# A change to a kernel

A Trainium2 kernel in raw Bass. Each change is traced through the code before it is run; then its result is given, and at the end why.

## The inputs

From the reference program:

~~~python
D_MODEL = 1024
BATCH = 1
SEQ = 256
DEPTH = 2
DEC_BATCH = 1
DEC_SEQ = 64
PAST_LEN = 256
CHUNK = 64
Q_BLOCK = 128
EPS = 1e-6
NEG_INF = -1e30
H_A = 4
DK_A = 32
DV_A = 64
GLA_RANK = 16
GLA_TAU = 16.0
H_D = 4
DK_D = 64
DV_D = 128
H_R = 4
DK_R = 64
DV_R = 64
ROPE_BASE = 10000.0
D_FF = 2816
W_GLA = H_A * DV_A
W_DIFF = H_D * DV_D
W_RET = H_R * DV_R
D_MIX = W_GLA + W_DIFF + W_RET
IN_SPLITS = (GLA_RANK, H_A * DK_A, H_A * DK_A, W_GLA, W_GLA,
             2 * H_D * DK_D, 2 * H_D * DK_D, W_DIFF,
             H_R * DK_R, H_R * DK_R, W_RET, W_RET)
D_IN = 3344
kernel_name = 'hymba_gla_diff_retention_macaron_step'
_drawn_inputs = setup_inputs
def setup_inputs(seed: int = 0) -> dict:
    key = jax.random.key(seed)
    ks = jax.random.split(key, 24)
    f32 = jnp.float32
    def nrm(k, shape, scale):
        return jax.random.normal(k, shape, f32) * scale
    def gain(k, shape):
        return 1.0 + 0.05 * jax.random.normal(k, shape, f32)
    return {
        'x_prompt': nrm(ks[0], (BATCH, SEQ, D_MODEL), 1.0),
        'x_sample': nrm(ks[1], (DEC_BATCH, DEC_SEQ, D_MODEL), 1.0),
        'cache_diff_k': nrm(ks[2], (DEPTH, DEC_BATCH, PAST_LEN, H_D, 2 * DK_D), 1.0),
        'cache_diff_v': nrm(ks[3], (DEPTH, DEC_BATCH, PAST_LEN, H_D, DV_D), 1.0),
        'state_gla': nrm(ks[4], (DEPTH, DEC_BATCH, H_A, DK_A, DV_A), 1.0),
        'state_ret': nrm(ks[5], (DEPTH, DEC_BATCH, H_R, DK_R, DV_R), 1.0),
        'ffn1_norm_pre': gain(ks[6], (DEPTH, D_MODEL)),
        'ffn1_w_up': nrm(ks[7], (DEPTH, D_MODEL, 2 * D_FF), D_MODEL ** -0.5),
        'ffn1_w_down': nrm(ks[8], (DEPTH, D_FF, D_MODEL), D_FF ** -0.5),
        'ffn1_norm_post': gain(ks[9], (DEPTH, D_MODEL)),
        'mix_norm_pre': gain(ks[10], (DEPTH, D_MODEL)),
        'w_in': nrm(ks[11], (DEPTH, D_MODEL, D_IN), D_MODEL ** -0.5),
        'w_gla_a2': nrm(ks[12], (DEPTH, GLA_RANK, H_A * DK_A), GLA_RANK ** -0.5),
        'b_gla_a': nrm(ks[13], (DEPTH, H_A * DK_A), 0.1),
        'gla_norm': gain(ks[14], (DEPTH, H_A, DV_A)),
        'diff_lambda': nrm(ks[15], (DEPTH, 4, DK_D), 0.1),
        'diff_subln': gain(ks[16], (DEPTH, DV_D)),
        'ret_norm': gain(ks[17], (DEPTH, H_R, DV_R)),
        'w_out': nrm(ks[18], (DEPTH, D_MIX, D_MODEL), D_MIX ** -0.5),
        'mix_norm_post': gain(ks[19], (DEPTH, D_MODEL)),
        'ffn2_norm_pre': gain(ks[20], (DEPTH, D_MODEL)),
        'ffn2_w_up': nrm(ks[21], (DEPTH, D_MODEL, 2 * D_FF), D_MODEL ** -0.5),
        'ffn2_w_down': nrm(ks[22], (DEPTH, D_FF, D_MODEL), D_FF ** -0.5),
        'ffn2_norm_post': gain(ks[23], (DEPTH, D_MODEL)),
    }
def setup_inputs(seed=0):
    import zlib
    import numpy as np
    out = dict(_drawn_inputs(seed))
    spreads = {}
    factors = {'diff_lambda': 3.473}
    for name, (base, spread) in spreads.items():
        noise = np.random.default_rng([zlib.crc32(name.encode()), seed]).standard_normal(out[name].shape)
        drawn = base * np.exp(spread * noise) if base else spread * noise
        out[name] = jnp.asarray(drawn.astype(out[name].dtype))
    for name, factor in factors.items():
        out[name] = (out[name] * factor).astype(out[name].dtype)
    return out
~~~

## The kernel

This version passes the check below. Parts that the changes do not touch are left out, as marked.

~~~python
from contextlib import ExitStack
import numpy as np
import concourse.bass as bass
from concourse import mybir
F32 = mybir.dt.float32
F32R = mybir.dt.float32r
U8 = mybir.dt.uint8
ACT = mybir.ActivationFunctionType
ALU = mybir.AluOpType
AX = mybir.AxisListType
P = 128
DEPTH, D, D_FF, D_IN = 2, 1024, 2816, 3344
T_P, T_S, PAST = 256, 64, 256
T = T_P + T_S
KD = D // P
KF = D_FF // P
TOK = (0, 128, 192)
EPS = 1e-6
RANK, H, DK_A, DV_A, DK_D, DV_D, DK_R, DV_R = 16, 4, 32, 64, 64, 128, 64, 64
# ... lines 20 to 25 left out
N_UP, N_DOWN, N_MIX, N_OUT = 2 * KF, 3 * KD, 27, KD
U_F1, U_MIX = 0, N_UP + N_DOWN
U_OUT = U_MIX + N_MIX
U_F2 = U_OUT + N_OUT
UNITS = U_F2 + N_UP + N_DOWN
SLOTS = 6
X_IN_BANK = (4, 5, 7)
X_BANK, Y_BANK = (0, 1, 4, 5, 7, 6), (0, 1, 4, 5, 7, 2)
G_F1, G_MIX = 0, KF + KD
G_OUT = G_MIX + N_MIX
G_F2 = G_OUT + N_OUT
GROUPS = G_F2 + KF + KD
GQ, GK, GV, RQ, RK, RV, GR, RG = 0, 1, 2, 4, 6, 8, 22, 24
# ... lines 39 to 41 left out
W_IN_TILE = (0, 1, 2, 3, 18, 19, 20, 21, 22, 23, 6, 10, 14, 7, 11, 15, 8, 12, 16, 9, 13, 17, 4, 5, 24, 25)
# ... lines 43 to 46 left out
LEVELS = (128, 64, 32, 16, 8, 4, 2, 1, 0)
SPLITS = DKK + DV + (GV, GV + 1, RV, RV + 1)
ATT = [(h, b) for h in range(H) for b in range(3)]
KEYS = (1, 2, 3)
# ... lines 51 to 88 left out
def milestones():
    pe, act, dve, pool = [], [], [], []
    for kind, *arg in SCHEDULE:
# ... lines 92 to 95 left out
        elif kind in ("tok", "ret_kt"):
# ... lines 97 to 117 left out
            dve += ["q_start", "k_end"]
        elif kind == "ketok":
            pe.append("ketok")
            act.append("ketok")
# ... lines 122 to 128 stand in the diff
            pe.append(f"ret_mu{n}")
            dve.append(f"ret_xc{n}")
        elif kind == "ret_dec":
            dve.append("ret_dec")
# ... lines 133 to 136 left out
        elif kind == "att_a":
            dve.append(f"att_a{n}")
        elif kind == "att_t":
            pe.append(f"att_t{n}")
            act.append(f"att_t{n}")
        elif kind == "att_o":
# ... lines 143 to 148 stand in the diff
            pe.append(f"ms_{n}")
        elif kind == "root":
            act.append(f"sqrt_{n}")
            dve.append(f"inv_{n}")
        elif kind == "gates":
            act.append("gates")
        elif kind == "spread":
            pe.append(f"spread{n}")
# ... lines 157 to 167 stand in the diff
        at[name] = (sum(x.shape[1] for x in parts), a.shape[1])
        parts.append(a.astype(np.float32))
    r = np.arange(P)
    add("ident", np.eye(P))
    add("ones", np.ones((P, 1)))
    add("eps", np.full((P, 1), EPS))
    lam = 0.8 - 0.6 * np.exp(-0.3 * np.arange(DEPTH))
# ... lines 175 to 191 stand in the diff
    for j in range(2):
        add(f"k_dec{j}", np.exp((last - loc)[None, :] * lg[2 * j + r // 64][:, None]))
    for j in range(2):
        add(f"q_dec{j}", np.exp((np.arange(T_S) + 1.0)[None, :] * lg[2 * j + r // 64][:, None]))
# ... lines 196 to 205 left out
    mean, pick = np.zeros((P, 8, 44)), np.zeros((P, 8, P))
    for q, (c, w) in ROW_AT.items():
        for h in range(w):
            rows = slice(h * P // w, (h + 1) * P // w)
            for g in (0, 32):
# ... lines 211 to 217 stand in the diff
        t = 64 * half[:, None] + np.arange(64)[None, :]
        s = r[:, None]
        m = (s // (2 * c) == t // (2 * c)) & (s % (2 * c) < c) & (t % (2 * c) >= c) if c else s == t
        m = np.concatenate([m, m & (half[:, None] == 1), m], axis=1)
        masks.append(m.reshape(P, -1, 2, c)[:, :, 1, :].reshape(P, -1) if c else m)
    return np.concatenate(parts, axis=1), at, np.concatenate(masks, axis=1).astype(np.uint8)
def build(nc, ins, outs, table_at):
    ctx = ExitStack()
    with ctx:
        def sb(name, shape, dt=F32):
            return ctx.enter_context(nc.sbuf_tensor(name, shape, dt))
        def sem(name):
            return ctx.enter_context(nc.semaphore(name))
        raw0 = (nc.sbuf_base + 31) // 32 * 32
        raw = [sb(f"raw{s}", [P, KD * P]) for s in range(SLOTS)]
        w_h = [sb(f"w_h{s}", [P, KD * P], F32R) for s in range(SLOTS)]
        w_l = [nc.alloc_sbuf_tensor_at(f"w_l{s}", [P, KD * P], F32R, offset=raw0 + s * 4 * KD * P) for s in range(SLOTS)]
# ... lines 235 to 241 stand in the diff
        pick = sb("pick", [P, 8, P], F32R)
        mask = sb("mask", [P, (6 + 2) * 96], U8)
        par = sb("par", [P, DEPTH, PARAMS])
        a2 = sb("a2", [P, DEPTH, P])
# ... lines 246 to 265 left out
        xn_h = place("xn_h", [P, KD, T], F32R)
        xn_l = place("xn_l", [P, KD, T], F32R)
# ... lines 268 to 295 left out
        probs_t = place("probs_t", [P, 3, P])
# ... lines 297 to 319 left out
        ps = ctx.enter_context(nc.psum_tensor("ps", [P, 8, 512], F32))
# ... lines 321 to 325 left out
        def slot(l, u):
            return (l * UNITS + u) % SLOTS
        def C(name):
            a, n = table_at[name]
            return const[:, a:a + n]
# ... lines 331 to 335 left out
        par_loaded, lam_loaded = sem("parameters_loaded"), sem("lambda_and_a2_loaded")
        tables_loaded = sem("tables_loaded")
        pick_loaded = sem("pick_loaded")
# ... lines 339 to 344 stand in the diff
        evac = sem("evac")
        x_new = sem("x_new")
        y_norm = sem("y_norm")
# ... lines 348 to 373 left out
        def mark(who, instruction, name):
            reached[who] = reached[who] % len(MILESTONES[who]) + 1
            assert place_of[who][name] == reached[who], (who, name, MILESTONES[who][reached[who] - 1])
            instruction.then_inc(mix[who], 1)
        def after(e, l, who, name):
            e.wait_ge(mix[who], l * len(MILESTONES[who]) + place_of[who][name])
        def then_pass(e):
# ... lines 381 to 386 stand in the diff
                sp.wait_ge(w_used, l * UNITS + u + 1)
                sp.dma_start(raw[s][:, 0:k * P].rearrange("p (k c) -> p k c", k=k), src).then_inc(raw_in[s], 16)
            def columns(w, l, c, r0=0, r1=D):
                return w[l, r0:r1, c].rearrange("(k p) c -> p k c", p=P)
            def up_pair(l, u0, w_up, q, i):
# ... lines 392 to 404 left out
            for k in range(KD):
# ... lines 406 to 410 left out
                sp.dma_start(raw[k // 2][:, k % 2 * 512:k % 2 * 512 + 512].rearrange("p (g c) -> p g c", g=2), rows[:, :, 0:2 * P]
                             ).then_inc(raw_in[k // 2] if k % 2 else raw_first[k // 2], 16)
            up_pair(0, U_F1, ins["ffn1_w_up"], 2, 0)
            sp.dma_start(const[:, P:FIRST], ins["tables"][:, P:FIRST]).then_inc(first_consts, 16)
            norms = ("ffn1_norm_post", "mix_norm_pre", "mix_norm_post", "ffn2_norm_pre", "ffn2_norm_post")
            for n, name in enumerate(norms):
                r = (n + 1) * DEPTH * KD
                sp.dma_start(par_in[r:r + DEPTH * KD, :], ins[name].rearrange("l (k p) -> (l k) p", p=P)).then_inc(par_loaded, 16)
            sp.dma_start(par_in[ROW_B:ROW_B + DEPTH, :], ins["b_gla_a"]).then_inc(par_loaded, 16)
            sp.dma_start(par_in[ROW_GLA:ROW_GLA + 2 * DEPTH, :], ins["gla_norm"].rearrange("l (j h) v -> (l j) (h v)", j=2)
                         ).then_inc(par_loaded, 16)
            sp.dma_start(par_in[ROW_ATT:ROW_ATT + DEPTH, :], ins["diff_subln"]).then_inc(par_loaded, 16)
            sp.dma_start(par_in[ROW_RET:ROW_RET + 2 * DEPTH, :], ins["ret_norm"].rearrange("l (j h) v -> (l j) (h v)", j=2)
# ... lines 424 to 437 stand in the diff
            for hf in range(2):
                r, c = half(0, hf)
                sp.wait_ge(y_rows, 2 * hf + 1)
                sp.dma_start(outs["y_prompt"][0, r * P:(r + 1) * P, c], x_out[:, r, c]).then_inc(y_stored, 16)
            for hf in range(2):
                r, c = half(2, hf)
                sp.wait_ge(y_last, hf + 1)
                sp.dma_start(outs["y_sample"][0, :, c], x_out[64:128, r, c]).then_inc(y_stored, 16)
# ... lines 446 to 452 left out
        def hi(act, l, u, i=0):
            if u >= UNITS:
                l, u = l + 1, u - UNITS
# ... lines 456 to 469 stand in the diff
                for k in range(1, KD):
                    pool.wait_ge(y_norm, (l * 3 + m) * KD + k + 1)
                    pool.tensor_tensor(x[:, k, :], x[:, k, :], y[:, k, :], ALU.add).then_inc(x_new, 1)
# ... lines 473 to 479 left out
            def dist(l, n):
                c = LEVELS[n]
                cols = slice(0, T_P if c >= 64 else T)
# ... lines 483 to 489 left out
            def qk(l, n):
                cols = slice(0, T_P if LEVELS[n] >= 64 else T)
# ... lines 492 to 497 left out
            pool.memset(a2[:, :, :], 0.0).then_inc(zeroed, 1)
            pool.memset(pick[:, :, :].bitcast(F32), 0.0).then_inc(zeroed, 1)
            for l in range(DEPTH):
                sum_x(l, 0)
                if l == 0:
                    for i in range(PIECES):
                        pool.wait_ge(w_used, SLOTS + 8 + 5 * i)
                        a, b = FIRST + i * (NCONST - FIRST) // PIECES, FIRST + (i + 1) * (NCONST - FIRST) // PIECES
                        pool.dma_start(const[:, a:b], ins["tables"][:, a:b]).then_inc(tables_loaded, 16)
                    pool.wait_ge(zeroed, 2)
                    pool.dma_start(pick[0:44, :, :].rearrange("p a b -> p (a b)"), ins["tables"][0:44, NCONST:]).then_inc(pick_loaded, 16)
                    pool.wait_ge(w_used, SLOTS + 8 + 5 * PIECES)
                    pool.dma_start(mask[:, :], ins["masks"]).then_inc(masks_loaded, 16)
                pool.wait_ge(w_used, SLOTS + l * UNITS + U_MIX)
# ... lines 512 to 524 left out
                for hh in range(2):
                    pool.dma_start(s0_r[64 * hh:64 * hh + 64, :, 64 * hh:64 * hh + 64],
                                   ins["state_ret"][l, 0].rearrange("(j h) d v -> h d j v", j=2)[hh]).then_inc(states_in, 16)
# ... lines 528 to 572 left out
            for hf in range(2):
                r, c = half(2, hf)
                pool.wait_ge(y_scaled, hf + 1)
                pool.tensor_tensor(x_out[:, r, c], x_out[:, r, c], x_in[:, r, c], ALU.add).then_inc(y_last, 1)
# ... lines 577 to 579 left out
        def _(pe):
            pe.sem_inc(w_used, SLOTS)
            def product(out, s, blk, xh, xl, first, last):
                w = slice(blk * P, blk * P + P)
# ... lines 584 to 589 stand in the diff
                    mm = product(ps[:, bank, 0:T], s, k, xh[:, k, :], xl[:, k, :], i == 0, i == KD - 1)
                if k1 == KD:
                    mm.then_inc(w_used, 1)
            def opening_step(l, u0, n, i, order=range(KD), xh=xn_h, xl=xn_l):
                pe.wait_ge(xn_lo, (l * 4 + n) * KD + i + 1)
# ... lines 595 to 601 stand in the diff
                for t in range(OPENING):
                    if t == OPENING - 1:
                        stat_x(l, m)
# ... lines 605 to 611 stand in the diff
            def stat_y(l, m):
                pe.wait_ge(y_acc, (l * 3 + m + 1) * (KD - 1) + 2)
                for i in range(3):
                    pe.matmul(ps_stat[:, i:i + 1], ssum[:, TOK[i]:TOK[i] + P], C("ones")[:, 0:1], start=i == 0, stop=False,
                              skip_group_check=True)
                pe.wait_ge(y_sq, (l * 3 + m + 1) * KD)
                for i in range(3):
                    mm = pe.matmul(ps_stat[:, i:i + 1], sq[1][:, TOK[i]:TOK[i] + P], C("ones")[:, 0:1], start=False, stop=True,
                                   skip_group_check=True)
# ... lines 621 to 630 left out
            def ffn(l, u0, g0, norm, n, m):
                def up_pair(i, q, free):
                    pe.wait_ge(w_lo, 6 * i + (l * UNITS + u0 + 2 * q + 2))
                    if free:
                        pe.wait_ge(evac, 3 * i + (l * GROUPS + g0 + q - 2))
# ... lines 636 to 646 left out
                def down_pair(i):
                    for b in range(2):
                        pe.wait_ge(evac, 2 * i + (l * GROUPS + g0 + KF + b - 1))
                        for t, (a, z_) in enumerate(THIRD):
                            u = u0 + N_UP + 3 * b + t
                            pe.wait_ge(w_lo, 6 * i + (l * UNITS + u + 1))
# ... lines 653 to 655 left out
                            mm.then_inc(w_used, 1)
# ... lines 657 to 659 left out
                if last:
                    pe.wait_ge(evac, l * GROUPS + g0 + KF)
# ... lines 662 to 664 left out
                if last:
                    pe.wait_ge(evac, l * GROUPS + g0 + KF + KD - 1)
                    pe.wait_ge(x_turned, 6)
                    turned(y, Y_BANK, 0, KD - 1, y_turn)
                    pe.wait_ge(evac, l * GROUPS + g0 + KF + KD)
# ... lines 670 to 691 left out
            def first_step(k):
                s = k // 2
                pe.wait_ge(w_hi if k % 2 else first_hi, s + 1)
# ... lines 695 to 697 left out
                pe.wait_ge(w_lo if k % 2 else first_lo, s + 1)
# ... lines 699 to 701 left out
                for t in range(OPENING):
                    mm = pe.matmul(ps[:, t, 0:T], w_h[s][:, first_block(t, k)], xn_l[:, k, :], start=False, stop=k == KD - 1)
                    if k == KD - 1:
                        mm.then_inc(w_used, 1)
            def first_opening():
# ... lines 707 to 713 left out
                pe.transpose(ps_m[:, 2, 0:2 * KD], par_in[0:2 * KD, :], C("ident")[0:2 * KD, 0:2 * KD]).then_inc(par_mm, 1)
# ... lines 715 to 723 left out
                pe.transpose(ps_m[:, 3, 0:ROWS], par_in[0:ROWS, :], C("ident")[0:ROWS, 0:ROWS]).then_inc(par_mm, 1)
# ... lines 725 to 737 left out
            def shared_free(l, kind, n=""):
                i = SHARED.index((kind, n))
                if i:
                    who, name = READER[SHARED[i - 1][0]]
                    after(pe, l, who, f"{name}{SHARED[i - 1][1]}")
                else:
                    pe.wait_ge(evac, l * GROUPS + G_MIX + OPENING)
            def mixer_step(l, kind, n):
                bank3 = ps[:, 3, :]
                if kind == "past":
                    pe.wait_ge(past_in, (l + 1) * 32)
                    pe.wait_ge(evac, l * GROUPS + G_MIX + OPENING + n + 1)
                    for h in range(H):
                        mm = pe.transpose(ps_m[:, n, h * P:(h + 1) * P], kc_raw[:, n, h * P:(h + 1) * P], C("ident"))
                    mark("pe", mm, f"kct{n}")
# ... lines 753 to 759 stand in the diff
                    shared_free(l, kind, n)
                    for i in range(3):
                        mm = pe.transpose(bank3[:, i * P:(i + 1) * P], z[:, PLACE[SPLITS[n]], TOK[i]:TOK[i] + P], C("ident"))
                    mark("pe", mm, f"tok{n}")
                elif kind == "level":
                    if n < 8:
                        after(pe, l, "pool", f"qk{n}")
                    if n:
# ... lines 768 to 774 stand in the diff
                        todo = [(0, 3, 0)]
                    elif n == 1:
                        todo = [(1, 0, 0), (0, 2, 0)]
# ... lines 778 to 794 left out
                elif kind == "gla_state":
# ... lines 796 to 799 left out
                    mark("pe", pe.matmul(ps[:, 4, 256:512], gk_tok[:, 2, :], gv_tok[:, 2, :], start=True, stop=True,
                                         skip_group_check=True), "gla_state")
                elif kind == "gla_o":
# ... lines 803 to 816 stand in the diff
                    shared_free(l, kind, n)
                    q, k = z[:, RQ + n, :], z[:, RK + n, :]
                    for at, w, si, ti, st in ((256, 256, 0, 0, True), (0, 128, P, P, False), (128, 128, TOK[2], TOK[2], False)):
                        for hh, bank in ((0, 3), (1, 7)):
                            r = half_rows(hh)
                            mm = pe.matmul(ps[:, bank, at:at + w], k[r, si:si + P], q[r, ti:ti + w], start=st, stop=at == 128,
                                           skip_group_check=True)
# ... lines 824 to 830 left out
                elif kind == "ret_state":
# ... lines 832 to 834 left out
                    for j in range(2):
                        c = slice(j * P, (j + 1) * P)
                        for i in range(2):
                            pe.matmul(bank3[:, 2 * j * P:(2 * j + 1) * P], rk_tok[:, i, c], rv_tok[:, i, c], start=i == 0, stop=i == 1,
                                      skip_group_check=True)
# ... lines 840 to 850 left out
                elif kind == "att_s":
                    h, b = ATT[n]
                    keys = KEYS[b] * P
                    pe.wait_ge(evac, l * GROUPS + G_MIX + DKK[h] + 2)
# ... lines 855 to 859 left out
                    else:
                        both = qz[:, h % 2, T_P:T + T_S]
                        pe.matmul(ps[:, 4, 0:PAST], both, kc_t[:, h, :], start=True, stop=True, skip_group_check=True)
                        mm = pe.matmul(ps[:, 4, PAST:keys], both, k[:, TOK[2]:T], start=True, stop=True, skip_group_check=True)
                    mark("pe", mm, f"att_s{n}")
                elif kind == "att_t":
                    after(pe, l, "dve", f"att_a{n}")
# ... lines 867 to 887 stand in the diff
                    if n == "a":
                        shared_free(l, kind, n)
                    elif n == "b":
# ... lines 891 to 898 left out
                    else:
                        for i in range(3):
                            mm = pe.matmul(ps[:, STAT_BANK[n], T + i:T + i + 1], z[:, STAT_OF[n], TOK[i]:TOK[i] + P], C("head128"), start=True, stop=True,
                                           skip_group_check=True)
                    mark("pe", mm, f"ms_{n}")
                elif kind == "spread":
# ... lines 905 to 907 left out
                    bank = 4 + j % 2
# ... lines 909 to 915 left out
                elif kind == "out":
                    if n == 0:
                        pe.wait_ge(evac, l * GROUPS + G_MIX + N_MIX)
                        after(pe, l, "act", "tok7")
                    opening_step(l, U_OUT, 2, n, HEAD_ORDER, xw_h, xw_l)
            for l in range(DEPTH):
# ... lines 922 to 925 left out
                for kind, *arg in SCHEDULE:
                    if kind == "part":
                        v, k0, k1 = arg
                        if k0 == 0:
                            pe.wait_ge(w_lo, l * UNITS + U_MIX + v + 1)
                            if G_PRIOR[v] is not None:
                                pe.wait_ge(evac, l * GROUPS + G_MIX + G_PRIOR[v] + 1)
# ... lines 933 to 935 left out
                for v in range(OPENING, N_OUT):
                    pe.wait_ge(w_lo, l * UNITS + U_OUT + v + 1)
                    if v >= 6:
                        pe.wait_ge(evac, l * GROUPS + G_OUT + v - 5)
# ... lines 940 to 945 left out
        def _(act):
            act.dma_start(const[:, 0:P], ins["tables"][:, 0:P]).then_inc(ident_loaded, 16)
            act.dma_start(par_in[0:DEPTH * KD, :], ins["ffn1_norm_pre"].rearrange("l (k p) -> (l k) p", p=P)).then_inc(gain_loaded, 16)
            for c in range(KD // 2):
                cols = slice(2 * c * P, 2 * (c + 1) * P)
                act.dma_start(x_in[64:128, 2, cols], ins["x_sample"][0, :, cols]).then_inc(x_chunk[c], 16)
# ... lines 952 to 954 left out
            def split_hi(l, n, k, src, gain):
                scale = 1.0 if gain is None else gains[l][:, gain, k:k + 1]
                dst = xw_h if gain is None else xn_h
                act.activation(dst[:, k, :], src[:, k, :], ACT.Copy, scale=scale).then_inc(xn_hi, 1)
# ... lines 959 to 991 left out
            def ffn(l, u0, norm, n):
# ... lines 993 to 1030 left out
                if last:
                    for hf in range(2):
                        act.wait_ge(x_turn, hf + 1)
                        for i in range(3):
                            r, c = half(i, hf)
                            act.activation(x_out[:, r, c], ps[:, X_BANK[2 * i + hf], :], ACT.Copy).then_inc(x_turned, 1)
# ... lines 1037 to 1044 left out
            def mixer_step(l, kind, n):
# ... lines 1046 to 1056 left out
                elif kind == "logit":
                    after(act, l, "pe", "logit")
                    mark("act", act.activation(wgt[0][:, :], ps[:, 7, 0:T], ACT.Abs, bias=smalls[l][:, C_BIAS:C_BIAS + 1]), "abs")
                    act.drain()
                    act.activation(wgt[0][:, :], wgt[0][:, :], ACT.Exp, scale=-1.0)
                    act.drain()
# ... lines 1063 to 1078 left out
                elif kind == "gla_keys":
# ... lines 1080 to 1083 left out
                    act.drain()
# ... lines 1085 to 1095 left out
                elif kind == "att_s":
                    b, s = ATT[n][1], n % 2
                    keys = KEYS[b] * P
# ... lines 1099 to 1102 left out
                                           accum_out=tiny[:, 12 + 2 * s + m:13 + 2 * s + m])
                    mark("act", i, f"att_e{n}")
                elif kind == "att_t":
                    keys = KEYS[ATT[n][1]]
# ... lines 1107 to 1121 stand in the diff
                        act.activation(z[:, 6:8, :], y[:, 6:8, :], ACT.Square)
                        i = act.activation(z[:, 2:4, :], y[:, 2:4, :], ACT.Square)
                    else:
                        i = act.activation(z[:, STAT_OF[n], :], y[:, STAT_OF[n], :], ACT.Square)
# ... lines 1126 to 1130 left out
                elif kind == "gates":
                    act.wait_ge(evac, l * GROUPS + G_MIX + N_MIX)
# ... lines 1133 to 1167 left out
            for hf in range(2):
                r, c = half(2, hf)
                act.wait_ge(y_turn, hf + 1)
                act.activation(x_in[:, r, c], ps[:, Y_BANK[4 + hf], :], ACT.Copy, scale=inv[:, 2:3]).then_inc(y_scaled, 1)
# ... lines 1172 to 1177 left out
        def _(dve):
# ... lines 1179 to 1184 left out
            def first_half_lo(k):
                s, c = k // 2, slice(k % 2 * 512, k % 2 * 512 + 512)
                dve.wait_ge(w_hi if k % 2 else first_hi, s + 1)
                dve.tensor_tensor(w_l[s][:, c], raw[s][:, c], w_h[s][:, c], ALU.subtract).then_inc(w_lo if k % 2 else first_lo, 1)
            def other_params():
# ... lines 1190 to 1192 left out
                                rows[:, 2 * KD:ROW_B].rearrange("p (n l k) -> p n l k", n=5, l=DEPTH))
                for at, r, w in ((C_BIAS, ROW_B, 1), (C_GLA, ROW_GLA, 2), (C_ATT, ROW_ATT, 1), (C_RET, ROW_RET, 2)):
                    i = dve.tensor_copy(par[:, :, 6 * KD + at:6 * KD + at + w],
                                        rows[:, r:r + DEPTH * w].rearrange("p (l w) -> p l w", w=w))
# ... lines 1197 to 1203 stand in the diff
                for l in range(DEPTH):
                    dve.tensor_scalar(smalls[l][:, C_ATT1:C_ATT1 + 1], smalls[l][:, C_ATT:C_ATT + 1],
                                      C("lam")[:, DEPTH + l:DEPTH + l + 1], None, ALU.mult)
                dve.drain()
                dve.tensor_reduce(lam_e[:, :], lam_p[:, :, :], axis=AX.X, op=ALU.add).then_inc(lam_s, 1)
            def lambda_final():
# ... lines 1210 to 1213 left out
                dve.drain()
                for l in range(DEPTH):
                    dve.tensor_tensor(smalls[l][:, C_LAM:C_LAM + 1], smalls[l][:, C_LAM:C_LAM + 1], C("lam")[:, l:l + 1], ALU.add)
                dve.drain()
# ... lines 1218 to 1220 left out
                dve.drain()
# ... lines 1222 to 1235 left out
            def add_first(k):
                dve.tensor_tensor(y[:, k, :], y[:, k, :], ps_rs[:, 0:T], ALU.mult).then_inc(y_norm, 1)
            def post(l, n, norm):
                add_first(0)
                dve.drain()
                dve.tensor_tensor(x[:, 0, :], x[:, 0, :], y[:, 0, :], ALU.add).then_inc(x_new, 1)
# ... lines 1242 to 1247 left out
            def sum_x(l, m):
                dve.wait_ge(sq_x, (l * 3 + m) * KD + 4)
                dve.scalar_tensor_tensor(ssum[:, :], y[:, 0, :], D * EPS / P, y[:, 1, :], ALU.add, ALU.add)
                dve.drain()
                dve.tensor_tensor(ssum[:, :], ssum[:, :], y[:, 2, :], ALU.add)
                dve.drain()
                dve.tensor_tensor(ssum[:, :], ssum[:, :], y[:, 3, :], ALU.add)
                dve.drain()
                dve.wait_ge(x_sum_hi, l * 3 + m + 1)
                dve.tensor_tensor(ssum[:, :], ssum[:, :], ssum_x[:, :], ALU.add).then_inc(x_sum, 1)
            def root_x(l, m):
                dve.wait_ge(x_root, l * 3 + m + 1)
                dve.reciprocal(rs[:, :], sq[0][:, :])
                dve.drain()
# ... lines 1262 to 1350 left out
            def mixer_step(l, kind, n):
# ... lines 1352 to 1366 left out
                elif kind == "level":
# ... lines 1368 to 1372 left out
                    elif n == 1:
                        dve.drain()
# ... lines 1375 to 1378 left out
                    else:
                        dve.drain()
# ... lines 1381 to 1409 left out
                elif kind == "att_s":
                    h, b = ATT[n]
                    keys, s = KEYS[b] * P, n % 2
# ... lines 1413 to 1421 left out
                    dve.drain()
                    mark("dve", dve.tensor_reduce(tiny[:, 8 + 2 * s:8 + 2 * s + maps], pr, axis=AX.X, op=ALU.max, negate=True),
                         f"att_max{n}")
                elif kind == "att_a":
                    b, s = ATT[n][1], n % 2
                    keys = KEYS[b] * P
# ... lines 1428 to 1432 left out
                    dve.drain()
                    if b < 2:
                        p1 = probs[:, s, keys:2 * keys]
                        dve.tensor_scalar(p1, p1, inv_p[:, 1:2], smalls[l][:, C_LAM:C_LAM + 1], ALU.mult, ALU.mult)
                        dve.drain()
                        i = dve.scalar_tensor_tensor(p0, p0, inv_p[:, 0:1], p1, ALU.mult, ALU.subtract)
# ... lines 1439 to 1449 stand in the diff
                elif kind == "ret_dec":
                    dve.drain()
                    for j in range(2):
                        dve.tensor_tensor(q_r[:, j, :], z[:, RQ + j, T_P:T], C(f"q_dec{j}"), ALU.mult)
# ... lines 1454 to 1476 left out
                elif kind == "ret_mu":
                    dve.drain()
                    after(dve, l, "pe", f"ret_mu{n}")
                    mark("dve", dve.tensor_tensor(y[:, 6 + n, :], y[:, 6 + n, :], bank3[:, 0:T], ALU.subtract), f"ret_xc{n}")
                elif kind == "root":
                    after(dve, l, "act", f"sqrt_{n}")
                    if n == "a":
                        dve.reciprocal(inv_a, root_a)
                        dve.drain()
                        dve.memset(inv_2[:, :].bitcast(F32), 0.0)
                        dve.drain()
                        dve.tensor_copy(inv_2[0:44, :], inv_a)
                        dve.drain()
# ... lines 1490 to 1493 left out
                elif kind == "spread":
# ... lines 1495 to 1500 left out
                    if n in (0, 1, 6, 7):
                        dve.drain()
# ... lines 1503 to 1510 left out
            for l in range(DEPTH):
# ... lines 1512 to 1544 left out
                for kind, *arg in SCHEDULE:
                    if kind == "part":
                        v, k0, k1 = arg
# ... lines 1548 to 1577 left out
def kernel(**inputs):
# ... lines 1579 to 1583 left out
    tables, table_at, masks = constants()
    arrays, ins, outs = {}, {}, {}
    for name in _INS + ["tables", "masks"]:
        a = _np.ascontiguousarray(tables if name == "tables" else masks if name == "masks" else inputs[name])
        arrays[f"in_{name}_dram"] = a
        ins[name] = nc.dram_tensor(f"in_{name}_dram", a.shape, _mybir.dt.from_np(a.dtype), kind="ExternalInput").ap()
    for name, shape in _OUTS.items():
        outs[name] = nc.dram_tensor(f"out_{name}_dram", shape, F32, kind="ExternalOutput").ap()
# ... lines 1592 to 1594 left out
~~~

## The check

Each version is built for the chip and then run in the instruction-level simulator with its race detector on. The run must end, and the outputs must be finite and agree with the reference within bounds. A version can fail by a data race, a semaphore race, a deadlock, NaN or inf, wrong values, a read of memory that it has not written, or a refusal by the build. The simulator fills memory that was never written with NaN and refuses most reads of bytes that still belong to an earlier tile.

## Change 1, to the kernel above

~~~diff
--- before.py
+++ after.py
@@ -122,7 +122,9 @@
         elif kind in ("gla_state", "ret_state"):
             pe.append(kind)
             dve.append(kind)
-        elif kind in ("gla_o", "rot", "ret_s", "ret_o"):
+        elif kind == "rot":
+            dve.append(f"rot{n}")
+        elif kind in ("gla_o", "ret_s", "ret_o"):
             pe.append(f"{kind}{n}")
             dve.append(f"{kind}{n}")
         elif kind == "ret_mu":
@@ -143,6 +145,7 @@
             pe.append(f"att_o{n}")
             if n % 3 == 2:
                 act.append(f"att_o{n}")
+                dve.append(f"att_o{n}")
         elif kind == "squares":
             act.append(f"squares_{n}")
         elif kind == "stat":
@@ -157,11 +160,10 @@
             dve.append(f"head{n}")
     return {"pe": pe, "act": act, "dve": dve, "pool": pool}
 MILESTONES = milestones()
-READER = {"tok": ("act", "tok"), "rot": ("dve", "rot"), "ret_kt": ("act", "ret_kt"), "ketok": ("act", "ketok"), "ret_s": ("dve", "ret_s"),
+READER = {"tok": ("act", "tok"), "ret_kt": ("act", "ret_kt"), "ketok": ("act", "ketok"), "ret_s": ("dve", "ret_s"),
           "ret_state": ("dve", "ret_state"), "ret_o": ("dve", "ret_o"), "ret_mu": ("dve", "ret_xc"), "stat": ("act", "sqrt_")}
 SHARED = [(kind, "" if not arg else arg[0]) for kind, *arg in SCHEDULE
-          if kind in READER and (kind, *arg) not in (("rot", 0), ("rot", 1), ("stat", "b"), ("stat", "c"))]
-ROT_BANK = (6, 7, 3, 3)
+          if kind in READER and (kind, *arg) not in (("stat", "b"), ("stat", "c"))]
 def constants():
     parts, at = [], {}
     def add(name, a):
@@ -175,17 +177,11 @@
     add("lam", np.tile(np.concatenate([lam, 1.0 - lam])[None, :], (P, 1)))
     add("mean64", np.kron(np.eye(2), np.ones((64, 64))) / 64.0)
     add("head128", np.ones((P, 1)) / 128.0)
-    rot = np.zeros((P, P))
-    for g in (0, 64):
-        for i in range(32):
-            rot[g + 32 + i, g + i] = -1.0
-            rot[g + i, g + 32 + i] = 1.0
-    add("rot", rot)
     pos = np.concatenate([np.arange(T_P), PAST + np.arange(T_S)]).astype(np.float32)
     inv = np.float32(10000.0) ** (-np.arange(32, dtype=np.float32) / np.float32(32))
     ang = pos[None, :] * inv[r % 32][:, None]
     add("cos", np.cos(ang.astype(np.float32)))
-    add("sin", np.sin(ang.astype(np.float32)))
+    add("sin", np.sin(ang.astype(np.float32)) * np.where(r % 64 < 32, -1.0, 1.0)[:, None])
     lg = np.log(1.0 - 2.0 ** (-5.0 - np.arange(H)))
     loc = np.concatenate([np.arange(T_P), np.arange(T_S)])
     last = np.concatenate([np.full(T_P, T_P - 1), np.full(T_S, T_S - 1)])
@@ -211,7 +207,6 @@
                 mean[rows, q, g + c + h] = w / P
                 pick[g + c + h, q, rows] = 1.0
     add("mean", mean.reshape(P, -1))
-    add("fold", r[:, None] % T_S == np.arange(T_S)[None, :])
     add("pick", pick.reshape(P, -1))
     masks, half = [], r // 64
     for c in LEVELS[2:]:
@@ -235,7 +230,7 @@
         x = sb("x", [P, KD, T])
         y = sb("y", [P, KD, T])
         NCONST = sum(n for _, n in table_at.values())
-        FIRST = table_at["rot"][0]
+        FIRST = table_at["cos"][0]
         N_PAR = 16 * 9
         NCONST -= 8 * P
         const = sb("const", [P, NCONST])
@@ -339,6 +334,7 @@
         zeroed = sem("a2_and_pick_zeroed")
         states_in = sem("states_in")
         masks_loaded = sem("masks_loaded")
+        turned_halves = [sem(f"rotary_halves_exchanged{n}") for n in range(4)]
         par_mm = sem("par_mm")
         raw_in = [sem(f"raw_in{s}") for s in range(SLOTS)]
         w_hi, w_lo, w_used = sem("w_hi"), sem("w_lo"), sem("w_used")
@@ -381,6 +377,8 @@
             e.sem_inc(passed, 1)
         block = ctx.enter_context(nc.Block())
         rearr = lambda t: t[:, :, :].rearrange("p a b -> p (a b)")
+        def low_rank(t, c):
+            return t[:, :].rearrange("p (k c) -> p k c", c=P)[:, :, c:c + RANK]
         @block.sync
         def _(sp):
             def load(l, u, s, src, k):
@@ -424,14 +422,23 @@
                          ).then_inc(par_loaded, 16)
             sp.wait_ge(zeroed, 1)
             sp.dma_start(a2[0:RANK, :, :], ins["w_gla_a2"].rearrange("l r c -> r l c")).then_inc(lam_loaded, 16)
+            sp.dma_start(a2[32:32 + RANK, :, :], ins["w_gla_a2"].rearrange("l r c -> r l c")).then_inc(lam_loaded, 16)
             sp.dma_start(lam_in[:, :, :, :].rearrange("p l a b -> p (l a b)"),
                          ins["diff_lambda"].rearrange("(o l) a b -> o (l a b)", o=1).broadcast_to([P, DEPTH * 4 * DK_D])
                          ).then_inc(lam_loaded, 16)
             for l in range(DEPTH):
                 ffn(l, U_F1, ins["ffn1_w_up"], ins["ffn1_w_down"], 1 if l == 0 else 0)
-                for v in range(N_MIX):
-                    c = 0 if v == 0 else RANK + W_IN_TILE[v - 1] * P
+                sp.wait_ge(w_used, l * UNITS + U_MIX + 1)
+                sp.dma_start(low_rank(raw[slot(l, U_MIX)], 0), columns(ins["w_in"], l, slice(0, RANK))
+                             ).then_inc(raw_in[slot(l, U_MIX)], 16)
+                for v in range(1, N_MIX):
+                    c = RANK + W_IN_TILE[v - 1] * P
                     load(l, U_MIX + v, slot(l, U_MIX + v), columns(ins["w_in"], l, slice(c, c + P)), KD)
+                    n = v - RQ - 7
+                    if 0 <= n < 4:
+                        sp.wait_ge(evac, l * GROUPS + G_MIX + RQ + n + 2)
+                        for g in range(0, P, 32):
+                            sp.dma_start(y[g:g + 32, n, :], z[g ^ 32:(g ^ 32) + 32, RQ + n, :]).then_inc(turned_halves[n], 16)
                 for v in range(N_OUT):
                     load(l, U_OUT + v, slot(l, U_OUT + v), columns(ins["w_out"], l, slice(v * P, v * P + P)), KD)
                 ffn(l, U_F2, ins["ffn2_w_up"], ins["ffn2_w_down"])
@@ -456,14 +463,20 @@
             if l < DEPTH:
                 s, cols = slot(l, u), blocks_of(u) * P
                 act.wait_ge(raw_in[s], 16 * i + landed(l, u))
-                act.activation(w_h[s][:, 0:cols], raw[s][:, 0:cols], ACT.Copy).then_inc(w_hi, 1)
+                if u == U_MIX:
+                    act.activation(low_rank(w_h[s], 0), low_rank(raw[s], 0), ACT.Copy).then_inc(w_hi, 1)
+                else:
+                    act.activation(w_h[s][:, 0:cols], raw[s][:, 0:cols], ACT.Copy).then_inc(w_hi, 1)
         def lo(dve, l, u, i=0):
             if u >= UNITS:
                 l, u = l + 1, u - UNITS
             if l < DEPTH:
                 s, cols = slot(l, u), blocks_of(u) * P
                 dve.wait_ge(w_hi, 6 * i + (l * UNITS + u + 1))
-                dve.tensor_tensor(w_l[s][:, 0:cols], raw[s][:, 0:cols], w_h[s][:, 0:cols], ALU.subtract).then_inc(w_lo, 1)
+                if u == U_MIX:
+                    dve.tensor_tensor(low_rank(w_h[s], 32), low_rank(raw[s], 0), low_rank(w_h[s], 0), ALU.subtract).then_inc(w_lo, 1)
+                else:
+                    dve.tensor_tensor(w_l[s][:, 0:cols], raw[s][:, 0:cols], w_h[s][:, 0:cols], ALU.subtract).then_inc(w_lo, 1)
         @block.gpsimd
         def _(pool):
             def add_y(l, m):
@@ -584,6 +597,13 @@
                 pe.matmul(out, w_h[s][:, w], xl, start=first, stop=False)
                 pe.matmul(out, w_l[s][:, w], xh, start=False, stop=False)
                 return pe.matmul(out, w_h[s][:, w], xh, start=False, stop=last)
+            def low_rank_part(s, bank, k0, k1):
+                for k in range(k0, k1):
+                    w = w_h[s][:, k * P:(k + 1) * P]
+                    pe.matmul(ps[:, bank, 0:T], w, xn_l[:, k, :], start=k == 0, stop=False)
+                    mm = pe.matmul(ps[:, bank, 0:T], w, xn_h[:, k, :], start=False, stop=k == KD - 1)
+                if k1 == KD:
+                    mm.then_inc(w_used, 1)
             def tile_part(s, bank, k0, k1, order=range(KD), xh=xn_h, xl=xn_l):
                 for i in range(k0, k1):
                     k = order[i]
@@ -595,7 +615,10 @@
                 for t in range(OPENING):
                     if i == 0:
                         pe.wait_ge(w_lo, l * UNITS + u0 + t + 1)
-                    tile_part(slot(l, u0 + t), t, i, i + 1, order, xh, xl)
+                    if u0 + t == U_MIX:
+                        low_rank_part(slot(l, u0 + t), t, i, i + 1)
+                    else:
+                        tile_part(slot(l, u0 + t), t, i, i + 1, order, xh, xl)
             def opening(l, u0, n, m):
                 for i in range(KD // 2):
                     opening_step(l, u0, n, i)
@@ -605,7 +628,10 @@
                     for i in range(KD // 2, KD):
                         if t == 0:
                             pe.wait_ge(xn_lo, (l * 4 + n) * KD + i + 1)
-                        tile_part(slot(l, u0 + t), t, i, i + 1)
+                        if u0 + t == U_MIX:
+                            low_rank_part(slot(l, u0 + t), t, i, i + 1)
+                        else:
+                            tile_part(slot(l, u0 + t), t, i, i + 1)
             def stat_x(l, m):
                 pe.wait_ge(x_sum, l * 3 + m + 1)
                 pe.matmul(ps_stat[:, 0:T], C("ones").broadcast_to([P, P]), ssum[:, :], start=True, stop=True).then_inc(x_stat, 1)
@@ -753,7 +779,7 @@
                 elif kind == "logit":
                     pe.wait_ge(evac, l * GROUPS + G_MIX + 1)
                     if l == 0:
-                        pe.wait_ge(lam_loaded, 32)
+                        pe.wait_ge(lam_loaded, 48)
                     mark("pe", pe.matmul(ps[:, 7, 0:T], a2[:, l, :], alr[:, :], start=True, stop=True), "logit")
                 elif kind == "tok":
                     pe.wait_ge(evac, l * GROUPS + G_MIX + SPLITS[n] + 2)
@@ -768,7 +794,6 @@
                         after(pe, l, "dve", f"score{n - 1}")
                     else:
                         after(pe, l, "act", "kct1")
-                        after(pe, l, "dve", "rot1")
                     qs, ks = (z[:, GQ, :], z[:, GK, :]) if n == 8 else (qk_w[n % 2][:, 0, :], qk_w[n % 2][:, 1, :])
                     todo = [(tile, at, b) for at, tile in ((0, 1), (1, 2), (2, 0)) for b in range(2) if n == 2 or (at, b) != (1, 0)]
                     if n == 0:
@@ -803,14 +828,6 @@
                     after(pe, l, "act", "placed")
                     pe.wait_ge(states_in, (l + 1) * 96)
                     mark("pe", heads_out(5 + n, n, scores, gv_tok, s0_a, q_s[:, :]), f"gla_o{n}")
-                elif kind == "rot":
-                    pe.wait_ge(evac, l * GROUPS + G_MIX + RQ + n + 2)
-                    if n >= 2:
-                        shared_free(l, kind, n)
-                    else:
-                        after(pe, l, "act", "abs")
-                        after(pe, l, "dve", "minus")
-                    mark("pe", pe.matmul(ps[:, ROT_BANK[n], 0:T], C("rot"), z[:, RQ + n, :], start=True, stop=True), f"rot{n}")
                 elif kind == "ret_s":
                     after(pe, l, "dve", "rot3")
                     after(pe, l, "dve", f"ret_s{n - 1}" if n else "score8")
@@ -867,21 +884,19 @@
                     after(pe, l, *(("act", f"att_t{n - 1}") if n else ("dve", "gla_o1")))
                     for kt in range(KEYS[ATT[n][1]]):
                         p = probs[:, n % 2, kt * P:(kt + 1) * P]
-                        if ATT[n][1] < 2:
-                            mm = pe.transpose(ps[:, 6, kt * P:(kt + 1) * P], p, C("ident"))
-                        else:
-                            mm = pe.matmul(ps[:, 6, kt * P:kt * P + T_S], p, C("fold"), start=True, stop=True)
+                        mm = pe.transpose(ps[:, 6, kt * P:(kt + 1) * P], p, C("ident"))
                     mark("pe", mm, f"att_t{n}")
                 elif kind == "att_o":
                     h, b = ATT[n]
                     after(pe, l, "act", f"att_t{n}")
                     if b == 0:
                         after(pe, l, "act", f"tok{4 + h}")
-                        after(pe, l, *(("act", f"att_o{n - 1}") if h else ("dve", "ret_s1")))
+                        if h:
+                            after(pe, l, "act", f"att_o{n - 1}")
+                        after(pe, l, "dve", f"att_o{n - 1}" if h else "ret_s1")
                     for kt in range(KEYS[b]):
                         v = vc[:, kt, h * P:(h + 1) * P] if b == 2 and kt < 2 else dv_tok[:, kt, h, :]
-                        o, w = (slice(b * P, (b + 1) * P), P) if b < 2 else (slice(T_P, T), T_S)
-                        mm = pe.matmul(ps[:, 7, o], v, probs_t[:, kt, 0:w], start=b == 0, stop=kt == b, skip_group_check=True)
+                        mm = pe.matmul(ps[:, 7, b * P:(b + 1) * P], v, probs_t[:, kt, :], start=b == 0, stop=kt == b, skip_group_check=True)
                     mark("pe", mm, f"att_o{n}")
                 elif kind == "stat":
                     after(pe, l, "act", f"squares_{n}")
@@ -1107,15 +1122,15 @@
                     after(act, l, "pe", f"att_t{n}")
                     if n:
                         after(act, l, "pe", f"att_o{n - 1}")
-                    w = P if ATT[n][1] < 2 else T_S
-                    mark("act", act.activation(probs_t[:, 0:keys, 0:w], ps[:, 6, 0:keys * P].rearrange("p (k c) -> p k c", c=P)[:, :, 0:w],
+                    mark("act", act.activation(probs_t[:, 0:keys, :], ps[:, 6, 0:keys * P].rearrange("p (k c) -> p k c", c=P),
                                                ACT.Copy), f"att_t{n}")
                 elif kind == "att_o":
                     if n % 3 == 2:
                         after(act, l, "pe", f"att_o{n}")
-                        mark("act", act.activation(y[:, 2 + n // 3, :], ps[:, 7, 0:T], ACT.Copy), f"att_o{n}")
+                        mark("act", act.activation(y[:, 2 + n // 3, 0:T_P], ps[:, 7, 0:T_P], ACT.Copy), f"att_o{n}")
                 elif kind == "squares":
                     act.drain()
+                    after(act, l, "dve", {"a": "att_o5", "b": "att_o8", "c": "att_o11"}[n])
                     if n == "a":
                         after(act, l, "dve", "ret_xc1")
                         act.activation(z[:, 0:2, :], y[:, 0:2, :], ACT.Square)
@@ -1197,7 +1212,7 @@
                 i.then_inc(params, 1)
                 dve.drain()
             def lambda_sums():
-                dve.wait_ge(lam_loaded, 32)
+                dve.wait_ge(lam_loaded, 48)
                 dve.wait_ge(first_consts, 16)
                 lam_v = lam_in[:, :, :, :].rearrange("p l (a b) d -> p (l a) b d", b=2)
                 dve.tensor_tensor(lam_p[:, :, :], lam_v[:, :, 0, :], lam_v[:, :, 1, :], ALU.mult)
@@ -1439,11 +1454,17 @@
                     else:
                         i = dve.tensor_scalar(p0, p0, inv_p[:, 0:1], smalls[l][:, C_MAPS:C_MAPS + 1], ALU.mult, ALU.mult)
                     mark("dve", i, f"att_a{n}")
+                elif kind == "att_o":
+                    if n % 3 == 2:
+                        after(dve, l, "pe", f"att_o{n}")
+                        v = y[:, 2 + n // 3, T_P:T]
+                        dve.tensor_copy(v, ps[:, 7, T_P:T])
+                        dve.drain()
+                        mark("dve", dve.tensor_tensor(v, v, ps[:, 7, T:T + T_S], ALU.add), f"att_o{n}")
                 elif kind == "rot":
-                    zt, t = z[:, RQ + n, :], y[:, 7, :]
-                    after(dve, l, "pe", f"rot{n}")
-                    dve.drain()
-                    dve.tensor_tensor(t, ps[:, ROT_BANK[n], 0:T], C("sin"), ALU.mult)
+                    zt, t = z[:, RQ + n, :], y[:, n, :]
+                    dve.wait_ge(turned_halves[n], (l + 1) * 64)
+                    dve.tensor_tensor(t, t, C("sin"), ALU.mult)
                     dve.tensor_tensor(zt, zt, C("cos"), ALU.mult)
                     dve.drain()
                     mark("dve", dve.tensor_tensor(zt, zt, t, ALU.add), f"rot{n}")
~~~

### Trace

1. The hunks in order:
 - `milestones`: PE loses rot0..3, and DVE gains att_o2, 5, 8, 11.
 - `READER`/`SHARED`: rot leaves the bank 3 chain, and `ROT_BANK` goes.
 - Constants: "rot" and "fold" go, "sin" gets a sign, and `FIRST` becomes the start of "cos".
 - Four semaphores `turned_halves`, and the helper `low_rank`.
 - SP: a second a2 copy at rows 32..47, a 16-column load for U_MIX, and four DMAs z→y per rotary tile.
 - `hi`/`lo`: U_MIX keeps its high part in w_h columns 0..15 and its low part in columns 32..47 of each block.
 - PE: `low_rank_part`; `lam_loaded` 32→48; level 0 drops rot1; the rot step is removed; att_t and att_o use 128 columns for b=2.
 - ACT: att_t full width, att_o reads bank 7 columns 0..255, and squares wait for DVE.
 - DVE: a new att_o reads bank 7 columns 256..383, and rot works from y tile n.

2. Slots for U_MIX. N_UP=44 and N_DOWN=24, so U_MIX=68; slot(0,68)=2. U_OUT=95, U_F2=103, UNITS=171, and slot(1,68)=239%6=5. SP waits `w_used` >= l*171+69, exactly what `load` would wait. One DMA gives 16 on `raw_in`, as before. ACT writes w_h columns 0..15 and bumps `w_hi`. DVE waits for it, writes columns 32..47, and bumps `w_lo`. PE waits `w_lo` before reading all 128 columns. Columns 16..31 and 48..127 keep earlier weights; the full-width up units filled this slot long before, so they are written and finite.

3. Does the low-rank product stay correct? Row j holds hi·(xh+xl) and row 32+j holds lo·(xh+xl). a2 rows 0..15 and 32..47 hold the same matrix, all others the memset zero, so the logit matmul adds the two parts. The accumulation starts at k=0 and stops at k=7, with one `w_used` increment. `alr` was already multiplied over all 128 partitions; its evacuation is left out. Three DMAs on `lam_loaded` give 48, which both printed waits now ask for. The a2 DMA follows `sp.wait_ge(zeroed, 1)`, and the first pool increment is the a2 memset.

4. Rotary DMAs. n=v-11, so v=11..14 serve n=0..3. For n=0 the wait is evac G_MIX+6, which includes group 5, the tile z[4]; for n=3 it is G_MIX+9, tile z[7]. g=0 reads rows 32..63, g=32 rows 0..31, g=64 rows 96..127, g=96 rows 64..95: each is a 32-row span. Old output row g+i was -z[g+32+i] and row g+32+i was z[g+i]; the sign in "sin" is -1 for r%64<32. The values agree. Four DMAs give 64 per layer on their own semaphore, and DVE waits (l+1)*64, the full total, so no partial count can satisfy it.

5. Is y[0..3] free when the DMA lands? The square sums read y[0..3] before DVE increments `x_sum`. PE's `stat_x` waits for that within the opening, and the evacuated group 5 comes after. Later, att_o0 waits ret_s1 on DVE, and ret_s0 waits rot3, so tiles 2 and 3 are consumed before att_o2 and att_o5 write them. Tiles 0 and 1 are later written by the GLA output; its position relative to rot0 and rot1 is left out, although the old level 0 waited for rot1. The z overwrite in rot follows the completion of the DMA reading z.

6. Can SP's new wait close a cycle? Before it, load 11 needed unit 5 used; the wait needs group 5 evacuated. The next load, 12, needs unit 6 used. A cycle through that load would need unit 12's split ahead of evac 5, seven units ahead with six slots. The printed lines show no such order.

7. Removed waits. PE's rot step carried waits for abs and minus, guarding bank 7. The next printed writer of bank 7 is ret_s, which waits for rot3 and score8; the score chain passes through qk on the pool, fed by the gate values. The old PE→DVE rot wait is replaced by `turned_halves`. "cos" and "sin" arrive under `tables_loaded`; the DVE wait for it is left out. Bank 3 users still chain through the recomputed `SHARED`.

8. DVE hazards in rot: `t` comes from a waited DMA, `zt` from an evac that SP waited for, and a drain precedes the add. This closes at that drain.

9. Attention arithmetic. For b=2, transposing 128 rows yields 64 columns per map. PE writes bank 7 columns 256..383. Only b=0 has start=True, one matmul, so the bits at 128..383 are clear and the first write overwrites. DVE copies 256..319, drains, then adds 320..383, one PSUM input each. Result: the old fold sum.

10. Who reads bank 7 after att_o2? ACT: `after(act, l, "pe", f"att_o{n}")`, then reads `ps[:, 7, 0:T_P]`. DVE: `after(dve, l, "pe", f"att_o{n}")`, then reads `ps[:, 7, T_P:T]` and `ps[:, 7, T:T+T_S]`. Both are released by the same PE milestone. Does either wait for the other? ACT's wait on DVE att_o5 is only in squares, after its read; DVE's step has none on ACT. So for n=2, 5, 8, 11 two engines read one bank over all four quadrants unordered. The Trainium skill's PSUM page says any two engines in one bank × quadrant collide, reads against reads and disjoint columns included.

11. Are the neighbours safe? PE's next att_o with b=0 waits for both att_o milestones, so overwriting is closed. Squares a, b, c wait for att_o5, 8, 11, matching the y tiles they read. The y writes of ACT (0..255) and DVE (256..319) are disjoint.

12. Weighing: the rotary exchange and low-rank packing close on printed lines. The unordered ACT and DVE reads of bank 7 are the one fault, first met at att_o2 of layer 0. Whether the detector reports read against read is the remaining doubt. The forecast is a PSUM bank conflict.

Verdict before the run: it fails with a data race (chance of passing: 41 in 100).

### Result

The version failed with a data race.

~~~text
PsumBankConflict: PSUM bank conflict (core 0): Activation READ(ps) and the earlier DVE READ(ps) both use PSUM bank 7, partitions 0-31, and nothing orders them: the earlier instruction is DVE instruction #360 and engine Activation is only synchronized with DVE instructions through #355.
Prior Instruction I-9272 : DVE TensorCopy wait:S[mix_pe]>=42 out=[dt.float32@y_set+896:[[2560, 128], [1, 64]]] in=[dt.float32@ps_set+3840:[[4096, 128], [1, 64]]] 
Current Instruction I-7419 : ACT Activation wait:S[mix_pe]>=42 out=[dt.float32@y_set+640:[[2560, 128], [1, 256]]] in=[dt.float32@ps_set+3584:[[4096, 128], [1, 256]], 0, 1, 0] func=ActivationFunctionType.Copy  update:S[mix_act]++1
~~~

## Trying a fix

Step 10 found this fault. DVE #360 copies bank 7 columns 256..319 and ACT reads 0..255, both released by `mix_pe`>=42. The repair needs one reader after the other; DVE waits for ACT's existing `att_o{n}` milestone, which covers both DVE reads.

~~~diff
--- before.py
+++ after.py
@@ -1458,4 +1458,5 @@
                     if n % 3 == 2:
                         after(dve, l, "pe", f"att_o{n}")
+                        after(dve, l, "act", f"att_o{n}")
                         v = y[:, 2 + n // 3, T_P:T]
                         dve.tensor_copy(v, ps[:, 7, T_P:T])
~~~

The activation that reads bank 7 carries the ACT milestone, so both DVE reads now follow its completion for all four heads. ACT's own step waits only for PE, so no cycle appears in the printed lines, and no milestone count changes. The next PE writer already waits for both readers. The remaining risk is a later fault in the squares or in layer 1 that this stop hid. Chance of passing: 84 in 100.

The patched version passed the check.

The passing run confirms that the added wait ends the bank 7 conflict and that no later fault that the check can see was hidden behind it; on a chip the patched version was not run. It cures the fault and gives up the overlap of ACT's read with the two DVE reads. DVE's wait on PE's `att_o{n}` is now implied by the wait on ACT and is redundant. The rotary exchange and the low-rank packing are kept.

## Why change 1 failed

The deciding rule comes from the Trainium skill's PSUM page and from the check alike: two engines on one bank and quadrant must be ordered, even for two reads in disjoint columns. Before the change ACT alone evacuated this result, with one read of `0:T`, so there was no second reader to order.

A chip would be harmed if the reads overlap: the page measured a ScalarE read against a VectorE read raising `PSUM_COLLISION`, with wrong data for colliding readers. The failing version was not run on a chip.

The trace in hindsight. The forecast before the first run was right, and step 10 decided it. The doubt in step 12, whether the detector reports a read against a read, is settled: it does. The patched version's pass also fits the closings on the rotary exchange, the low-rank packing and the fold sum, which it keeps, for the simulator only.

Parts rested on left-out lines: step 3 on the evacuation into `alr`, step 5 on where the GLA output falls relative to rot0 and rot1, step 6 on the order of splits, step 7 on the table wait and the gate chain into `qk`, and step 11 on `STAT_OF` for squares b and c.

To carry over. When a change lets two engines access one PSUM bank and quadrant, as in an evacuation split between ScalarE and VectorE, check that a wait, direct or through other engines, orders the two accesses, even if both only read and their columns are disjoint. A common wait on the producing matmul does not order them.
